# A change to a kernel

A Trainium2 kernel in raw Bass. Each change is traced through the code before it is run; then its result is given, and at the end why.

## The inputs

From the reference program:

~~~python
D_MODEL = 1024
BATCH = 1
SEQ = 1024
DEPTH = 2
DEC_BATCH = 8
DEC_SEQ = 8
PAST_LEN = 1024
PAGE_SIZE = 128
N_A = (DEPTH + 1) // 2
N_C = DEPTH // 2
HD = 64
H_A = (D_MODEL // 2) // HD
KVH = 2
HPG = H_A // KVH
L_CMP = 32
L_SEL = 64
N_SEL = 8
WINDOW = 512
ROPE_THETA = 10000.0
Q_BLOCK = 128
FORCE_BONUS = 1.0e4
NEG_INF = -1.0e30
TINY = 1.0e-30
C_B = D_MODEL // 2
CONV_W = 31
D_C = D_MODEL
POOL_WINDOWS = (2, 4, 8, 16)
N_POOL_GROUPS = 4
G_C = D_C // N_POOL_GROUPS
POOL_HIST = max(POOL_WINDOWS) - 1
D_FF = int(math.ceil(8 * D_MODEL / 3 / 256)) * 256
ALPHA = (2 * DEPTH) ** 0.25
BETA = (8 * DEPTH) ** -0.25
Q_COLS = H_A * HD
KV_COLS = KVH * HD
GATE_COLS = 3 * H_A
IN_A = Q_COLS + 6 * KV_COLS + GATE_COLS + 2 * C_B
OUT_A = Q_COLS + C_B
kernel_name = 'nsa_conformer_pool_deepnorm_step'
~~~

The reference program's inputs, by name, type and shape:

~~~text
x_prompt: float32 [1, 1024, 1024]
x_sample: float32 [8, 8, 1024]
cache_kv: float32 [1, 80, 128, 4, 2, 64]
state_win: float32 [1, 8, 512, 2, 2, 64]
state_conv: float32 [1, 8, 30, 512]
state_pool: float32 [1, 8, 15, 1024]
page_table: int32 [8, 8]
w_in_a: float32 [1, 1024, 2328]
w_cmp_k: float32 [1, 32, 64, 64]
pe_cmp_k: float32 [1, 32, 64]
w_cmp_v: float32 [1, 32, 64, 64]
pe_cmp_v: float32 [1, 32, 64]
conv_w: float32 [1, 31, 512]
conv_b: float32 [1, 512]
conv_ln_g: float32 [1, 512]
conv_ln_b: float32 [1, 512]
w_out_a: float32 [1, 1024, 1024]
w_in_c: float32 [1, 1024, 1024]
w_grp_c: float32 [1, 4, 256, 256]
scale_c: float32 [1, 1024]
w_out_c: float32 [1, 1024, 1024]
ln1_g: float32 [2, 1024]
ln1_b: float32 [2, 1024]
ln2_g: float32 [2, 1024]
ln2_b: float32 [2, 1024]
w1: float32 [2, 1024, 2816]
w3: float32 [2, 1024, 2816]
w2: float32 [2, 2816, 1024]
~~~

## The kernel

This version passes the check below. Parts that the changes do not touch are left out, as marked.

~~~python
from contextlib import ExitStack
import concourse.bass as bass
from concourse import mybir
F32 = mybir.dt.float32
F32R = mybir.dt.float32r
I32 = mybir.dt.int32
ACT = mybir.ActivationFunctionType
ALU = mybir.AluOpType
AX = mybir.AxisListType
P = 128
D = 1024
KT = D // P
NP_TOK = 1024
SB, SS = 8, 8
T = NP_TOK + SB * SS
CH = 364
NCH = 3
TP = CH * NCH
LAST = NP_TOK - 2 * CH
HD, G, R = 64, 2, 4
QT_N = NP_TOK // P
CW = 31
CT = 4
UEP = CW - 1 + NP_TOK
UES = CW - 1 + SS
UEW = UEP + SB * UES
FT = 22
FG = FT // 2
NB = 32
PAGES = 8
JOB = 32
BATCH = 8
NPOOL = 80
BIG = 1.0e30
TINY = 1.0e-30
EPS = 1e-5
SCALE = HD ** -0.5
ALPHA = 4 ** 0.25
TAKEN = -3.0e38
# ... lines 40 to 61 left out
PR_LN = PR_SC + 8
PR_N = PR_LN + 64
AC_CAUS, AC_WM = 0, P
AC_CMA = AC_WM + 640
AC_CMM = AC_CMA + QT_N * NB
AC_SB = AC_CMM + QT_N * NB
AC_N = AC_SB + QT_N * 16
# ... lines 69 to 74 left out
def build(nc, xT, wst, params, consts, att_c, smp_c, cosT, sinT, pe_t, cw_k, cw_v, hist_c, hist_p, invc,
# ... lines 76 to 78 left out
    def place(name, shape, dt, at):
        return nc.alloc_sbuf_tensor_at(name, shape, dt, offset=at)
    def size(*dims):
        n = 4
        for d in dims:
            n *= d
        return -(-n // 32) * 32
    def region(n):
        at = base[0]
        base[0] += n
        return at
    r_x = region(2 * size(KT, TP))
    r_y = region(size(KT, TP))
    r_w = region(3 * size(RING, 1024))
    r_c = region(size(3 * P) + size(PR_N))
    r_f = base[0]
    end = nc.sbuf_usable_end
    XH = place("XH", [P, KT, TP], F32R, r_x)
    XL = place("XL", [P, KT, TP], F32R, r_x + size(KT, TP))
    XHf, XLf = XH[:, :, :].bitcast(F32), XL[:, :, :].bitcast(F32)
# ... lines 99 to 104 left out
    PR = place("PR", [P, PR_N], F32, r_c + size(3 * P))
    ident, ones_d, ones_c = CST[:, 0, :], CST[:, 1, :], CST[:, 2, :]
    QT = place("QT", [P, R, TP], F32, r_y)
    KV4 = place("KV4", [P, 4, TP], F32, r_y + size(R, TP))
    KV2 = place("KV2", [P, 2, TP], F32, r_f)
    CA = place("CA", [P, CT, TP], F32, r_f + size(2, TP))
    r_u = r_f + size(2, TP) + size(CT, TP)
    UE = place("UE", [P, CT, UEW], F32, r_u)
    r_t = r_u + size(CT, UEW)
    COS = place("COS", [P, TP], F32, r_t)
    SIN = place("SIN", [P, TP], F32, r_t + size(TP))
    ROT = place("ROT", [P, TP], F32, r_t + 2 * size(TP))
    SG = place("SG", [P, TP], F32, r_t + 3 * size(TP))
    GT = place("GT", [24, TP], F32, r_t + 3 * size(TP))
    PTAB = place("PTAB", [1, 64], I32, r_t + 4 * size(TP))
# ... lines 120 to 126 stand in the diff
    PG = place("PG", [P, 2, JOB, P], F32, r_x)
    CWK = place("CWK", [P, 32, P], F32, r_x + size(64, P))
    CWV = place("CWV", [P, 32, P], F32, r_x + size(96, P))
    g_bytes = size(16, 256) + size(2, 512) + size(2, 512)
    KVP = [place(f"KVP{i}", [P, 16, 2, P], F32, r_x + i * g_bytes) for i in range(2)]
    KWS = [place(f"KWS{i}", [P, 2, W_HIST], F32, r_x + i * g_bytes + size(16, 256)) for i in range(2)]
    VWS = [place(f"VWS{i}", [P, 2, 4, P], F32, r_x + i * g_bytes + size(16, 256) + size(2, 512)) for i in range(2)]
    VN = place("VN", [SS, 2, SB, P], F32, r_x + 2 * g_bytes)
    VCS = place("VCS", [NB, SB, P], F32, r_x + 2 * g_bytes + size(16, P))
# ... lines 136 to 141 stand in the diff
        a[0] += size(*shape[1:])
        return t
    ATC = scratch("ATC", [P, AC_N])
    KCT = scratch("KCT", [P, NB * (1 + SB)])
    VBD = scratch("VBD", [P, G, R * HD])
# ... lines 147 to 153 stand in the diff
    ST = scratch("ST", [P, 288])
    assert a[0] <= r_t + 3 * size(TP), (a[0], r_t)
    KR = place("KR", [P, 2, NB * (1 + SB)], F32, a[0] - size(288) - size(256) - size(512) - size(1024))
    f = [r_f]
    def ffn_t(name, shape, dt=F32):
# ... lines 159 to 178 left out
    with ctx:
        PS = ctx.enter_context(nc.psum_tensor("PS", [P, 8, 512], F32))
        def sem(name):
            return ctx.enter_context(nc.semaphore(name))
# ... lines 183 to 192 left out
        set_free = {s: [sem(f"set_free_{s}_{q}") for q in range(2)] for s in ("f0", "f1")}
# ... lines 194 to 201 left out
        dv = sem("dv")
# ... lines 203 to 222 left out
        s_pv, s_mixed, s_outT, s_ms = sem("s_pv"), sem("s_mixed"), sem("s_outT"), sem("s_ms")
        ms_hi = sem("ms_hi")
        ln_in, ln_mean, ln_cent, ln_sq = sem("ln_in"), sem("ln_mean"), sem("ln_cent"), sem("ln_sq")
        ln_var, ln_ve, ln_sqrt, ln_norm, ln_hi, ln_x = (sem("ln_var"), sem("ln_ve"), sem("ln_sqrt"), sem("ln_norm"),
                                                 sem("ln_hi"), sem("ln_x"))
# ... lines 228 to 234 stand in the diff
        silu_done = [sem("silu_done0"), sem("silu_done1")]
        ht_done = [sem("ht_done0"), sem("ht_done1")]
        hh_done = [sem("hh_done0"), sem("hh_done1")]
        hl_done = [sem("hl_done0"), sem("hl_done1")]
        y_full = [sem("y_full0"), sem("y_full1")]
# ... lines 240 to 246 left out
        N_PROMPT_UNITS = []
# ... lines 248 to 254 left out
        units = N_PROMPT_UNITS
        first = [min(4, -(-u[5] // 2)) if u[5] > 1 else 1 for u in units]
        t1_upto = [0]
        for u, n in zip(units, first):
            t1_upto.append(t1_upto[-1] + (u[5] > n))
        big = [n for n, u in enumerate(units) if u[2] != "cmp"]
        big_upto = [0]
# ... lines 262 to 267 stand in the diff
            for k, name in enumerate(("vs", "vw")):
                for h in range(2):
                    yield [(kv(name)[:, (4 * h + j) * P:(4 * h + j + 1) * P], P, P) for j in range(4)], \
                        VNAT[:, k, 4 * h:4 * h + 4, :], P
            for k, name in enumerate(("vs", "vw")):
# ... lines 273 to 281 left out
        def page_loads(eng, job, part):
# ... lines 283 to 285 left out
            for i0 in range(0, n, BATCH):
                at = JOB * b + n * part + i0
# ... lines 288 to 292 left out
        def _(sp):
# ... lines 294 to 324 left out
            sp.wait_ge(gated, CT)
# ... lines 326 to 331 left out
            for bb in range(2):
                for g in range(G):
                    for r in range(R):
                        at = 32 * (2 * bb + g) + r * SS
                        sp.dma_start(GNS[at:at + SS, :, :], rows[g, r, bb]).then_inc(g_in, 16)
            sp.wait_ge(conv_step, 2 * CW * CT)
            sp.wait_ge(roped, 6)
            sp.wait_ge(kv_stored, 9 * 16)
            sp.dma_start(ATC[:, :], att_c).then_inc(att_c_loaded, 16)
# ... lines 341 to 367 left out
        def _(pool):
# ... lines 369 to 379 left out
        def _(pe):
# ... lines 381 to 506 left out
            for gi in range(4):
                b2 = gi % 2
                def pairs():
                    for bb in range(2):
                        for g in range(G):
                            j = 2 * bb + g
                            at = NP_TOK + (2 * gi + bb) * SS
                            yield bb, g, slice(32 * j, 32 * j + 32), slice(g * HD, g * HD + HD), \
                                QS[g * HD:g * HD + HD, 2 * gi + bb, :, :].rearrange("p r s -> p (r s)"), at
                if gi:
                    pe.wait_ge(s_ms, gi)
# ... lines 518 to 563 left out
                for bb, g, rows, feat, q, at in pairs():
                    j = 32 * (2 * bb + g)
                    for k in range(8):
                        pe.matmul(PS[rows, 7, 2 * HD:3 * HD], PTB[:, k // 4, (k % 4) * P + j:(k % 4) * P + j + 32],
                                  KVP[b2][:, 8 * bb + k, 1, feat], start=(k == 0), stop=False)
                    mm = pe.matmul(PS[rows, 7, 2 * HD:3 * HD], PTB[0:SS, 0, 4 * P + j:4 * P + j + 32],
                                   VN[:, 0, 2 * gi + bb, feat], start=False, stop=True)
                mm.then_inc(s_pv, 1)
                pe.wait_ge(s_mixed, gi + 1)
# ... lines 573 to 578 stand in the diff
                feat = slice(g * HD, g * HD + HD)
                if n >= 2:
# ... lines 581 to 600 stand in the diff
                    mm = pe.transpose(PS[:, 4, k * P:(k + 1) * P], src[:, k * P:(k + 1) * P], ident)
                mm.then_inc(p_t0, 1)
# ... lines 603 to 608 stand in the diff
            def values(n):
# ... lines 610 to 652 stand in the diff
                    pe.wait_ge(set_free[st][bank_set], use + 1)
                    tile(n, s, bank_set, st)
                def second(n, s, it, last=False):
                    pe.wait_ge(w_split, n + (2 + RING))
                    for q in range(2):
# ... lines 658 to 678 left out
                with pe.Fori(1, FG) as it:
                    at = 6 * it - 2
# ... lines 681 to 704 left out
        def _(act):
# ... lines 706 to 713 left out
            for k in range(KT):
                act.wait_ge(x_loaded, 16 * KT)
                act.activation(XH[:, k, :], XRAW[:, k, :], ACT.Copy).then_inc(x_hi, 1)
            rots = sgs = 0
            act.wait_ge(hist_loaded, 16 * CT)
            for n, name in enumerate(IN_ORDER):
                src = banks(n % 2)
                act.wait_ge(full["in"], n + 1)
                if name in ("ks", "kw") or name[0] == "q":
                    dst = QT[:, int(name[1]), :] if name[0] == "q" else kv(name)
                    act.activation(chunks(dst), src, ACT.Copy).then_inc(rot_full, 1)
# ... lines 725 to 738 left out
                elif name[:2] == "ga":
                    c = int(name[2])
                    act.activation(UE[:, c, CW - 1:CW - 1 + 2 * CH].rearrange("p (c t) -> p c t", c=2), src[:, 0:2, :], ACT.Copy).then_inc(ga_full, 1)
                    act.activation(UE[:, c, CW - 1 + 2 * CH:UEP], src[:, 2, 0:LAST], ACT.Copy).then_inc(ga_full, 1)
                    act.activation(UE[:, c, UEP:].rearrange("p (b u) -> p b u", b=SB)[:, :, CW - 1:],
                                   src[:, 2, LAST:LAST + SB * SS].rearrange("p (b s) -> p b s", b=SB), ACT.Copy).then_inc(ga_full, 1)
                    act.wait_ge(ga_full, 3 * (c + 1))
                elif name == "gl":
                    act.wait_ge(sg_free, CT)
                    act.activation(chunks(GT[0:24, :]), src[0:24], ACT.Sigmoid).then_inc(gl_done, 1)
                    act.wait_ge(gl_done, 1)
                else:
                    act.activation(chunks(kv(name)), src, ACT.Copy).then_inc(kv_evac, 1)
# ... lines 752 to 761 left out
            for n, (srcs, dst, rows) in enumerate(TURNS):
# ... lines 763 to 766 left out
                act.activation(dst, PS[0:rows, 4 + n % 2, 0:4 * P].rearrange("p (j t) -> p j t", j=4), ACT.Copy).then_inc(turned_out, 1)
            act.wait_ge(turned, T_GATE + 1)
            act.activation(GN[:, :, :].rearrange("p i n -> p (i n)"), PS[:, 4 + T_GATE % 2, 0:QT_N * 24], ACT.Copy).then_inc(turned_out, 1)
# ... lines 770 to 776 left out
            act.wait_ge(vbd_in, G * R)
            act.sem_inc(turned_out, 1)
            turn = 0
            for gi in range(4):
                act.wait_ge(s_cexp_in, gi + 1)
                act.activation(ST[:, 32:64], ST[:, 0:32], ACT.Exp, scale=SCALE).then_inc(s_cexp, 1)
# ... lines 783 to 789 left out
                for kind in range(2):
                    act.wait_ge(s_masked, 2 * gi + kind + 1)
                    n = (W_HIST, 8 * P)[kind] + SS
                    act.activation(PB[:, kind, 0:n], PB[:, kind, 0:n], ACT.Exp, bias=ST[:, 200 + kind:201 + kind], scale=SCALE,
                                   accum_out=ST[:, 204 + kind:205 + kind]).then_inc(s_exp, 1)
                    if kind == 0:
# ... lines 796 to 798 left out
                        act.wait_ge(s_pv, 3 * gi + 1)
                        move([(PTB[:, 0, 0:4 * P], PS[:, 6, 0:4 * P])])
                        move([(PTB[0:SS, 0, 4 * P:5 * P], PS[0:SS, 6, 0:P])])
                    else:
                        act.wait_ge(s_pv, 3 * gi + 2)
# ... lines 804 to 823 stand in the diff
                def square(c):
                    act.wait_ge(ln_cent, b + c + 1)
                    act.wait_ge(ln_var, b + c)
                    act.activation(SQ[:, :, :], Y[:, :, c * CH:(c + 1) * CH], ACT.Square).then_inc(ln_sq, 1)
                def root(c):
                    act.wait_ge(ln_ve, b + c + 1)
                    act.activation(RS[:, c % 2, :], RS[:, c % 2, :], ACT.Sqrt).then_inc(ln_sqrt, 1)
                def high(c):
                    for k in range(KT):
                        act.wait_ge(wn_scaled, KT * (b - NCH + c) + k + 1)
                        act.activation(XH[:, k, c * CH:(c + 1) * CH], Y[:, k, c * CH:(c + 1) * CH], ACT.Identity,
                                       bias=PR[:, bias + k:bias + k + 1]).then_inc(wn_hi, 1)
                def whole(c):
                    for k in range(KT):
                        act.wait_ge(wn_scaled if last else wn_lo, KT * ((b - NCH) + c) + k + 1)
                        y = Y[:, k, c * CH:(c + 1) * CH]
                        act.activation(y, y, ACT.Identity, bias=PR[:, bias + k:bias + k + 1]).then_inc(wn_y, 1)
# ... lines 841 to 857 left out
                whole(1)
                high(2)
                whole(2)
            conv_norm()
            act.wait_ge(s_ms, 4)
# ... lines 863 to 891 stand in the diff
                    for q in range(2):
                        act.wait_ge(full[st], it * 4 + (2 * q + 1))
                        if q or not first_pair:
                            act.wait_ge(ht_done[1 - q], it * 1 + q + ht_base[0])
                        act.activation(chunks(SL[:, :]), banks(0), ACT.Silu).then_inc(silu_done[q], 1)
# ... lines 897 to 901 left out
                        act.activation(HH[:, q, :], HT[:, q, :], ACT.Copy).then_inc(hh_done[q], 1)
# ... lines 903 to 910 left out
            act.wait_ge(wn_lo, KT * NCH * 2)
# ... lines 912 to 916 left out
            for m in range(KT):
                src = banks(m % 2)
                act.wait_ge(full["inc"], m + 1)
                act.activation(UP[:, m, PH:PH + 2 * CH].rearrange("p (c t) -> p c t", c=2), src[:, 0:2, :], ACT.Copy).then_inc(up_in, 1)
                act.activation(UP[:, m, PH + 2 * CH:PUP], src[:, 2, 0:LAST], ACT.Copy).then_inc(up_in, 1)
                act.activation(UP[:, m, PUP:].rearrange("p (b u) -> p b u", b=SB)[:, :, PH:],
                               src[:, 2, LAST:LAST + SB * SS].rearrange("p (b s) -> p b s", b=SB), ACT.Copy).then_inc(up_in, 1)
                act.wait_ge(up_in, 5 * m + 3)
                act.sem_inc(free["inc"], 1)
                act.activation(POUT[:, m, 0, :], UP[:, m, NP_TOK:PUP], ACT.Copy).then_inc(up_in, 1)
                act.activation(POUT[:, m, 1:, :], UP[:, m, PUP:].rearrange("p (b u) -> p b u", b=SB)[:, :, SS:], ACT.Copy).then_inc(up_in, 1)
            act.wait_ge(up_in, 5 * KT)
            act.dma_start(poolT, POUT[:, :, :, :]).then_inc(stored, 16)
            for m in range(KT):
                act.wait_ge(d_done, 2 * (m + 1))
                act.wait_ge(full["inc"], KT)
                act.activation(XH[:, m, 0:NP_TOK], UP[:, m, PH:PUP], ACT.Copy).then_inc(dh_done, 1)
                act.activation(XH[:, m, NP_TOK:T].rearrange("p (b s) -> p b s", b=SB),
                               UP[:, m, PUP:].rearrange("p (b u) -> p b u", b=SB)[:, :, PH:], ACT.Copy).then_inc(dh_done, 1)
            for m in range(KT):
                act.wait_ge(full["grp"], 2 * (m // 2) + 2)
                act.activation(chunks(XH[:, m, :]), banks(m % 2), ACT.Identity, scale=PR[:, PR_SC + m:PR_SC + m + 1]).then_inc(zh_done, 1)
# ... lines 939 to 941 left out
            for c in range(NCH):
                act.wait_ge(wn_y, KT * (3 * NCH + c + 1))
                act.dma_start(yT[:, :, c * CH:(c + 1) * CH], Y[:, :, c * CH:(c + 1) * CH]).then_inc(stored, 16)
            act.wait_ge(stored, 16 * (1 + 1 + NCH))
            act.wait_ge(kv_stored, 9 * 16)
        @block.vector
        def _(dve):
            chain = [0]
            def link(ins):
                chain[0] += 1
                ins.then_inc(dv, 1)
                dve.wait_ge(dv, chain[0])
# ... lines 954 to 960 left out
            for k in range(KT):
                dve.wait_ge(x_hi, k + 1)
                dve.tensor_tensor(XL[:, k, :], XRAW[:, k, :], XHf[:, k, :], ALU.subtract).then_inc(x_split, 1)
            dve.wait_ge(c_loaded, 5 * 16)
            rots = [0]
            def rope(dst):
                rots[0] += 1
                dve.wait_ge(rot_full, 5 * rots[0])
                dve.tensor_tensor(dst, dst, COS[:, :], ALU.mult).then_inc(dv, 1)
                dve.tensor_tensor(ROT[:, :], ROT[:, :], SIN[:, :], ALU.mult).then_inc(dv, 1)
                chain[0] += 2
                dve.wait_ge(dv, chain[0])
                dve.tensor_tensor(dst, dst, ROT[:, :], ALU.add).then_inc(roped, 1)
                dve.wait_ge(roped, rots[0])
                dve.sem_inc(rot_free, 1)
            def gate(c):
                dve.wait_ge(sg_full, c + 1)
                dve.wait_ge(ga_full, 3 * (c + 1))
                dve.tensor_tensor(UE[:, c, CW - 1:UEP], UE[:, c, CW - 1:UEP], SG[:, 0:NP_TOK], ALU.mult).then_inc(dv, 1)
                s = UE[:, c, UEP:].rearrange("p (b u) -> p b u", b=SB)[:, :, CW - 1:]
                dve.tensor_tensor(s, s, SG[:, NP_TOK:T].rearrange("p (b s) -> p b s", b=SB), ALU.mult).then_inc(dv, 1)
# ... lines 982 to 985 left out
            def conv(c, taps):
                for j in taps:
                    w = PR[:, PR_CW + c * CW + j:PR_CW + c * CW + j + 1]
                    parts = [(CA[:, c, 0:NP_TOK], UE[:, c, j:j + NP_TOK]),
# ... lines 990 to 1017 left out
            dve.wait_ge(conv_step, 2 * CW * CT)
# ... lines 1019 to 1022 left out
            dve.memset(VBD[:, :, :], 0.0).then_inc(vbd_zero, 1)
# ... lines 1024 to 1028 left out
            for kind in range(2):
                bias = ST[:, 250 + kind:251 + kind]
# ... lines 1031 to 1039 left out
            dve.tensor_tensor(KCT[:, :], KCT[:, :], rotc, ALU.add).then_inc(kct_done, 1)
# ... lines 1041 to 1043 left out
            for gi in range(4):
# ... lines 1045 to 1047 left out
                sc = ST[:, 0:32]
                link(dve.tensor_reduce(ST[:, 190:191], PS[:, 5, 0:NB], AX.X, ALU.max))
                dve.tensor_scalar(sc, PS[:, 5, 0:NB], ST[:, 190:191], None, ALU.subtract).then_inc(s_cexp_in, 1)
# ... lines 1051 to 1053 left out
                dve.tensor_scalar(ST[:, 64:96], ST[:, 32:64], ST[:, 191:192], None, ALU.mult).then_inc(s_pc, 1)
# ... lines 1055 to 1057 left out
                def masked(kind, parts):
# ... lines 1059 to 1061 left out
                    dve.tensor_scalar(ST[:, 200 + kind:201 + kind], ST[:, 194:195], -SCALE, None, ALU.mult).then_inc(s_masked, 1)
# ... lines 1063 to 1085 left out
                dve.scalar_tensor_tensor(out=o, in0=PS[:, 7, 2 * HD:3 * HD], scalar=ST[:, 205:206], in1=o, op0=ALU.mult, op1=ALU.add).then_inc(s_mixed, 1)
                dve.wait_ge(s_outT, gi + 1)
                for g in range(G):
                    for bb in range(2):
                        at = (2 * gi + bb) * SS
                        src = PS[0:HD, 5, 128 + 32 * (2 * bb + g):128 + 32 * (2 * bb + g) + 32]
                        link(dve.tensor_copy(MS[g * HD:(g + 1) * HD, :, at:at + SS], src.rearrange("p (r s) -> p r s", r=R)))
                dve.sem_inc(s_ms, 1)
            def centre(x, nk, b, c):
                dve.wait_ge(ln_mean, b + c + 1)
                mean = PS[:, c:c + 1, 0:CH].to_broadcast([P, nk, CH])
                dve.tensor_tensor(x, x, mean, ALU.subtract).then_inc(ln_cent, 1)
# ... lines 1098 to 1103 stand in the diff
                    dve.tensor_scalar(RSC[:, :], PS[:, 3 + c, 0:CH], EPS, None, ALU.add).then_inc(ln_ve, 1)
                    dve.wait_ge(ln_sqrt, c + 1)
                    link(dve.reciprocal(RSC[:, :], RSC[:, :]))
                    dve.wait_ge(ln_cent, c + 1)
                    link(dve.tensor_tensor(x, x, RSC[:, None, :].to_broadcast([P, CT, CH]), ALU.mult))
                    for k in range(CT):
                        dve.tensor_scalar(x[:, k, :], x[:, k, :], PR[:, PR_CG + k:PR_CG + k + 1], PR[:, PR_CN + k:PR_CN + k + 1],
                                          ALU.mult, ALU.add).then_inc(dv, 1)
# ... lines 1112 to 1119 stand in the diff
                b = NCH * L
                gain, bias = PR_LN + g_at, PR_LN + g_at + KT
                def plus_eps(c):
                    dve.wait_ge(ln_var, b + c + 1)
                    dve.tensor_scalar(RS[:, c % 2, :], PS[:, 3 + c, 0:CH], EPS, None, ALU.add).then_inc(ln_ve, 1)
                def scale(c):
# ... lines 1126 to 1128 left out
                    for k in range(KT):
                        y = Y[:, k, c * CH:(c + 1) * CH]
                        dve.scalar_tensor_tensor(out=y, in0=y, scalar=PR[:, gain + k:gain + k + 1], in1=RS[:, c % 2, :],
                                                 op0=ALU.mult, op1=ALU.mult).then_inc(wn_scaled, 1)
                def low(c):
                    dve.wait_ge(wn_scaled, KT * (b - NCH + c + 1))
                    for k in range(KT):
                        at = slice(c * CH, (c + 1) * CH)
                        dve.wait_ge(wn_hi, KT * (b - NCH + c) + k + 1)
                        dve.scalar_tensor_tensor(out=XL[:, k, at], in0=Y[:, k, at], scalar=PR[:, bias + k:bias + k + 1],
                                                 in1=XHf[:, k, at], op0=ALU.add, op1=ALU.subtract).then_inc(wn_lo, 1)
# ... lines 1140 to 1151 left out
                        scale(c + 1)
            dve.wait_ge(s_exp, 8)
            dve.sem_inc(ln_in, NCH)
            conv_norm()
            dve.wait_ge(ms_hi, 1)
# ... lines 1157 to 1212 stand in the diff
                    dve.wait_ge(p_ot, i)
                dve.wait_ge(p_pv, n + 1)
                o = OC[:, :, g, :]
                t = OTMP[:, :].rearrange("p (r d) -> p r d", r=R)
                def branch(bank, col):
                    return PS[:, bank, col:col + R * HD].rearrange("p (r d) -> p r d", r=R)
                link(dve.tensor_tensor(o, branch(6, 0), gates[:, 0, :, None].to_broadcast([P, R, HD]), ALU.mult))
                link(dve.tensor_tensor(t, branch(6, R * HD), ST[:, 240:244, None].to_broadcast([P, R, HD]), ALU.mult))
# ... lines 1221 to 1246 stand in the diff
                    dve.wait_ge(full[st], m + 1)
                    y = chunks(Y[:, m, :])
                    dve.scalar_tensor_tensor(out=y, in0=y, scalar=ALPHA, in1=banks(m % 2), op0=ALU.mult, op1=ALU.add).then_inc(dv, 1)
                    chain[0] += 1
                    dve.wait_ge(dv, chain[0])
                    dve.sem_inc(free[st], 1)
                dve.sem_inc(ln_in, NCH)
            pairs_done = [0]
            def ffn(st):
                def hidden(it, q):
                    dve.wait_ge(full[st], it * 4 + (2 * q + 2))
                    dve.wait_ge(silu_done[q], it + (1 + pairs_done[0]))
                    dve.tensor_tensor(chunks(HT[:, q, :]), chunks(SL[:, :]), banks(1), ALU.mult).then_inc(ht_done[q], 1)
                    dve.wait_ge(ht_done[q], it + (1 + pairs_done[0]))
                    dve.sem_inc(set_free[st][1], 1)
                def low(it, q):
                    dve.wait_ge(hh_done[q], it + (1 + pairs_done[0]))
                    dve.tensor_tensor(HL[:, q, :], HT[:, q, :], HHf[:, q, :], ALU.subtract).then_inc(hl_done[q], 1)
                def sums(it, first_time, last=False):
                    order = [(m, c) for c in range(NCH) for m in range(KT)] if last else \
                        [(m, c) for m in range(KT) for c in range(NCH)]
                    if first_time:
                        dve.wait_ge(wn_y, KT * NCH * (2 * (pairs_done[0] // FG) + 1))
# ... lines 1270 to 1314 left out
            for m in range(KT):
# ... lines 1316 to 1318 left out
                for s in range(group + 1):
                    dst = SUM[:, s % 2, :]
                    lo = 2 * w - 1
# ... lines 1322 to 1324 left out
                for lo, hi in ((PH, PUP), (PUP + PH, PUW)):
                    dve.scalar_tensor_tensor(out=UP[:, m, lo:hi], in0=src[:, lo:hi], scalar=1.0 / w, in1=UP[:, m, lo:hi],
                                             op0=ALU.mult, op1=ALU.subtract).then_inc(d_done, 1)
                dve.wait_ge(d_done, 2 * m + 2)
            for m in range(KT):
                dve.wait_ge(dh_done, 2 * m + 2)
                link(dve.tensor_tensor(XL[:, m, 0:NP_TOK], UP[:, m, PH:PUP], XHf[:, m, 0:NP_TOK], ALU.subtract))
                dve.tensor_tensor(XL[:, m, NP_TOK:T].rearrange("p (b s) -> p b s", b=SB),
                                  UP[:, m, PUP:].rearrange("p (b u) -> p b u", b=SB)[:, :, PH:],
                                  XHf[:, m, NP_TOK:T].rearrange("p (b s) -> p b s", b=SB), ALU.subtract).then_inc(dl_done, 1)
            for m in range(KT):
                dve.wait_ge(zh_done, m + 1)
                dve.scalar_tensor_tensor(out=chunks(XL[:, m, :]), in0=banks(m % 2), scalar=PR[:, PR_SC + m:PR_SC + m + 1],
                                         in1=chunks(XHf[:, m, :]), op0=ALU.mult, op1=ALU.subtract).then_inc(zl_done, 1)
# ... lines 1339 to 1345 left out
def constants():
# ... lines 1347 to 1361 left out
    kw = np.arange(640)
    wm = np.where((kw[None] > q[:, None]) & (kw[None] <= 512 + q[:, None]), 0, -BIG).astype(f)
    cma, sb = np.zeros((P, QT_N, NB), f), np.zeros((P, QT_N, 16), f)
# ... lines 1365 to 1450 left out
def results(o):
# ... lines 1452 to 1454 left out
    kv = kvT[:4].transpose(2, 0, 1).reshape(TP, 4, G, HD)
    win = kvT[4:].transpose(2, 0, 1).reshape(TP, 2, G, HD)
# ... lines 1457 to 1476 left out
~~~

## The check

Each version is built for the chip and then run in the instruction-level simulator with its race detector on. The run must end, and the outputs must be finite and agree with the reference within bounds. A version can fail by a data race, a semaphore race, a deadlock, NaN or inf, wrong values, a read of memory that it has not written, or a refusal by the build. The simulator fills memory that was never written with NaN and refuses most reads of bytes that still belong to an earlier tile.

## Change 1, to the kernel above

~~~diff
--- before.py
+++ after.py
@@ -120,7 +120,7 @@
     GN = place("GN", [P, QT_N, 24], F32, r_t + 4 * size(TP) + 256)
     GNS = place("GNS", [P, 4, 3], F32, r_t + 4 * size(TP) + 256 + size(QT_N * 24))
     MS = place("MS", [P, R, SB * SS], F32, r_t + 4 * size(TP) + 256 + size(QT_N * 24) + 64)
-    assert 256 + r_t + 4 * size(TP) + 256 + size(QT_N * 24) + 64 + 1024 <= end
+    assert size(P) + r_t + 4 * size(TP) + 256 + size(QT_N * 24) + 64 + 1024 <= end
     def kv(name):
         i = KV_AT[name]
         return KV4[:, i, :] if i < 4 else KV2[:, i - 4, :]
@@ -136,6 +136,18 @@
     SMC = place("SMC", [P, SC_N], F32, r_x + 2 * g_bytes + size(24, P))
     assert 2 * g_bytes + size(24, P) + size(SC_N) <= 2 * size(KT, TP)
     VNAT = place("VNAT", [P, 2, QT_N, P], F32, r_y + size(R, TP))
+    r_xh, r_xl = r_x + size(4, TP), r_x + size(KT, TP) + size(4, TP)
+    QH = place("QH", [P, R, TP], F32R, r_xh)
+    QL = place("QL", [P, R, TP], F32R, r_y)
+    KH2 = place("KH2", [P, 2, TP], F32R, r_xl)
+    KH = [KH2[:, i, :] for i in range(2)]
+    KL = [place("KL0", [P, TP], F32R, r_y + size(R, TP) + size(2, TP)), place("KL1", [P, TP], F32R, r_f)]
+    VH = place("VH", [P, 2, QT_N, P], F32R, r_xl + size(2, TP))
+    VL = place("VL", [P, 2, QT_N, P], F32R, r_y + size(R, TP))
+    KCH = place("KCH", [P, NB], F32R, r_xl + size(2, TP) + size(2 * QT_N, P))
+    KCL = place("KCL", [P, NB], F32R, r_xl + size(2, TP) + size(2 * QT_N, P) + size(NB))
+    assert size(2, TP) + size(2 * QT_N, P) + size(2 * NB) <= size(4, TP)
+    TL = [place("TL0", [P, 1024], F32R, r_f + size(TP)), place("TL1", [P, 1024], F32R, r_t + 3 * size(TP))]
     a = [r_u]
     def scratch(name, shape, dt=F32):
         t = place(name, shape, dt, a[0])
@@ -147,7 +159,9 @@
     QS = scratch("QS", [P, SB, R, SS])
     pb_at = a[0]
     PB = scratch("PB", [P, 2, 1056])
+    TH = place("TH", [P, 2, 8 * P], F32R, a[0])
     PTB = scratch("PTB", [P, 2, 8 * P])
+    PTC = place("PTC", [P, P], F32, r_t + 4 * size(TP) + 256 + size(QT_N * 24) + 64 + 1024)
     SMASK = scratch("SMASK", [P, 1024])
     OC = scratch("OC", [P, R, G, HD])
     OTMP = scratch("OTMP", [P, R * HD])
@@ -228,7 +242,10 @@
         cv_act = sem("cv_act")
         wn_scaled, wn_hi, wn_lo, wn_y = sem("wn_scaled"), sem("wn_hi"), sem("wn_lo"), sem("wn_y")
         p_scores, p_masked, p_exp = sem("p_scores"), sem("p_masked"), sem("p_exp")
-        p_cin, p_cexp = sem("p_cin"), sem("p_cexp")
+        p_cin, p_cexp, p_cpc = sem("p_cin"), sem("p_cexp"), sem("p_cpc")
+        q_hi, q_lo = sem("q_hi"), sem("q_lo")
+        p_h0, p_h1 = sem("p_h0"), sem("p_h1")
+        cv_hi, cv_lo = sem("cv_hi"), sem("cv_lo")
         p_t0, p_t1, p_c0, p_c1 = sem("p_t0"), sem("p_t1"), sem("p_c0"), sem("p_c1")
         p_pv, p_mixed = sem("p_pv"), sem("p_mixed")
         p_ot, p_ohi, p_olo = sem("p_ot"), sem("p_ohi"), sem("p_olo")
@@ -262,6 +279,11 @@
         for u in units:
             big_upto.append(big_upto[-1] + (u[2] != "cmp"))
         last_of = {(u[0], u[1]): n for n, u in enumerate(units)}
+        OUT_AT = 2
+        GU = 1 + 2 * R
+        SPLITS = [(QT[:, r, :], QH[:, r, :], QL[:, r, :]) for r in range(R)] + \
+            [(kv("ks"), KH[0], KL[0][:, :]), (kv("kw"), KH[1], KL[1][:, :]),
+             (KCT[:, 0:NB], KCH[:, :], KCL[:, :]), (VNAT[:, :, :, :], VH[:, :, :, :], VL[:, :, :, :])]
         N_STORES = []
         block = ctx.enter_context(nc.Block())
         def turns():
@@ -573,6 +595,10 @@
                 pe.transpose(PS[0:HD, 5, 128:256], OC[:, 0, 0, :], ident).then_inc(s_outT, 1)
             pe.wait_ge(s_ms, 4)
             conv_norm()
+            def product(out, w, x, start=True, stop=True):
+                pe.matmul(out, w[0], x[0], start=start, stop=False)
+                pe.matmul(out, w[1], x[0], start=False, stop=False)
+                return pe.matmul(out, w[0], x[1], start=False, stop=stop)
             def scores(n):
                 i, g, kind, r, k0, nk = units[n]
                 b = 2 * (n % 2)
@@ -581,20 +607,24 @@
                     pe.wait_ge(p_masked, n - 1)
                 if kind == "cmp":
                     for h in range(R):
-                        mm = pe.matmul(PS[:, b, h * NB:(h + 1) * NB], QT[feat, h, i * P:(i + 1) * P], KCT[feat, 0:NB],
-                                       start=True, stop=True)
+                        q = [t[feat, h, i * P:(i + 1) * P] for t in (QH, QL)]
+                        mm = product(PS[:, b, h * NB:(h + 1) * NB], q, [t[feat, :] for t in (KCH, KCL)])
                 else:
-                    src = kv("ks" if kind == "sel" else "kw")
+                    q = [t[feat, r, i * P:(i + 1) * P] for t in (QH, QL)]
+                    keys = [t[kind == "win"] for t in (KH, KL)]
                     for h in range(-(-nk // 4)):
                         w = min(4, nk - 4 * h) * P
                         at = (k0 + 4 * h) * P
-                        mm = pe.matmul(PS[:, b + h, 0:w], QT[feat, r, i * P:(i + 1) * P], src[feat, at:at + w],
-                                       start=True, stop=True)
+                        mm = product(PS[:, b + h, 0:w], q, [t[feat, at:at + w] for t in keys])
                 mm.then_inc(p_scores, 1)
             def turn_probs(n):
                 i, g, kind, r, k0, nk = units[n]
-                src = ST[:, 0:P] if kind == "cmp" else PB[:, n % 2, :]
-                pe.wait_ge(p_exp, n + 1)
+                if kind == "cmp":
+                    src = ST[:, 0:P]
+                    pe.wait_ge(p_cpc, n // GU + 1)
+                else:
+                    src = PB[:, n % 2, :]
+                    pe.wait_ge(p_exp, big_upto[n + 1])
                 if n >= 1:
                     pe.wait_ge(p_c0, n)
                 for k in range(first[n]):
@@ -603,6 +633,8 @@
                 if nk > first[n]:
                     if t1_upto[n]:
                         pe.wait_ge(p_c1, t1_upto[n])
+                    if outs[0]:
+                        pe.wait_ge(p_olo, outs[0])
                     for k in range(first[n], nk):
                         mm = pe.transpose(PS[:, 5, (k - first[n]) * P:(k - first[n] + 1) * P], src[:, k * P:(k + 1) * P], ident)
                     mm.then_inc(p_t1, 1)
@@ -610,43 +642,46 @@
                 i, g, kind, r, k0, nk = units[n]
                 pe.wait_ge(p_c0, n + 1)
                 if kind == "cmp":
-                    if 2 * i + g:
-                        pe.wait_ge(p_mixed, 2 * i + g)
-                    mm = pe.matmul(PS[:, 6, 0:R * HD], PTB[:, n % 2, 0:P], VBD[:, g, :], start=True, stop=True)
+                    if n // GU:
+                        pe.wait_ge(p_mixed, n // GU)
+                    mm = pe.matmul(PS[:, 6, 0:R * HD], PTC[:, :], VBD[:, g, :], start=True, stop=True)
                 else:
                     out = PS[:, 6, (R + r) * HD:(R + r + 1) * HD] if kind == "win" else PS[:, 7, r * HD:(r + 1) * HD]
-                    v = VNAT[:, 1 if kind == "win" else 0, :, :]
+                    v = 1 if kind == "win" else 0
                     for k in range(nk):
                         if k == first[n]:
                             pe.wait_ge(p_c1, t1_upto[n + 1])
-                        mm = pe.matmul(out, PTB[:, n % 2, k * P:(k + 1) * P], v[:, k0 + k, g * HD:(g + 1) * HD],
-                                       start=(k == 0), stop=(k == nk - 1))
+                        at = slice(k * P, (k + 1) * P)
+                        mm = product(out, (TH[:, n % 2, at], TL[n % 2][:, at]),
+                                     [t[:, v, k0 + k, g * HD:(g + 1) * HD] for t in (VH, VL)], k == 0, k == nk - 1)
                 mm.then_inc(p_pv, 1)
-            def turn_out(i):
+            outs = [0]
+            def turn_out(i, n):
                 pe.wait_ge(p_mixed, 2 * i + 2)
                 if i:
                     pe.wait_ge(p_olo, i)
-                if t1_at:
-                    pe.wait_ge(p_c1, t1_at)
+                if t1_upto[n]:
+                    pe.wait_ge(p_c1, t1_upto[n])
                 for r in range(R):
                     mm = pe.transpose(PS[:, 5, r * P:(r + 1) * P], OC[:, r, :, :].rearrange("p g d -> p (g d)"), ident)
                 mm.then_inc(p_ot, 1)
-            pe.wait_ge(ln_x, NCH)
+                outs[0] += 1
+            pe.wait_ge(q_lo, len(SPLITS))
             scores(0)
             scores(1)
             for n, u in enumerate(units):
-                if u[2] == "win" and u[1] == 0 and u[3] == 0 and u[0]:
-                    t1_at = t1_upto[n]
-                    turn_out(u[0] - 1)
-                    pe.wait_ge(p_olo, u[0])
                 turn_probs(n)
                 if n + 2 < len(units):
                     scores(n + 2)
-                values(n)
-            t1_at = t1_upto[len(units)]
-            turn_out(QT_N - 1)
+                if n:
+                    values(n - 1)
+                if u[0] and n % (2 * GU) == OUT_AT:
+                    turn_out(u[0] - 1, n + 1)
+            values(len(units) - 1)
+            turn_out(QT_N - 1, len(units))
             pe.wait_ge(p_olo, QT_N)
             pe.wait_ge(p_mixed, 2 * QT_N)
+            pe.wait_ge(cv_lo, CT)
             project("out", AT_OUT, KT)
             def ffn(st, layer, n0):
                 def hidden(n, s, bank_set, use):
@@ -804,20 +839,29 @@
                         move([(PTB[:, 0, 0:4 * P], PS[:, 6, 0:4 * P])])
                         move([(PTB[:, 1, 0:4 * P], PS[:, 6, 0:4 * P])])
                         move([(PTB[0:SS, 0, 4 * P:5 * P], PS[0:SS, 6, 0:P])])
+            def split_high(n):
+                src, hi, _ = SPLITS[n]
+                act.activation(hi, src, ACT.Copy).then_inc(q_hi, 1)
             def conv_norm():
+                act.wait_ge(s_ms, 4)
+                act.wait_ge(s_outT, 4)
+                for n in range(R):
+                    split_high(n)
                 for c in range(NCH):
                     act.wait_ge(ln_cent, c + 1)
                     if c:
                         act.wait_ge(ln_var, c)
                     act.activation(SQC[:, :, :], CA[:, :, c * CH:(c + 1) * CH], ACT.Square).then_inc(ln_sq, 1)
+                    split_high(R + c)
+                split_high(R + 3)
                 for c in range(NCH):
                     x = CA[:, :, c * CH:(c + 1) * CH]
                     act.wait_ge(ln_ve, c + 1)
                     act.activation(RSC[:, :], RSC[:, :], ACT.Sqrt).then_inc(ln_sqrt, 1)
+                for c in range(NCH):
+                    x = CA[:, :, c * CH:(c + 1) * CH]
                     act.wait_ge(ln_norm, c + 1)
                     act.activation(x, x, ACT.Silu).then_inc(cv_act, 1)
-                    act.wait_ge(cv_act, c + 1)
-                    act.activation(XH[:, 4:8, c * CH:(c + 1) * CH], x, ACT.Copy).then_inc(ln_hi, 1)
             def wide_norm(L, g_at, last=False):
                 b = NCH * L
                 bias = PR_LN + g_at + KT
@@ -863,29 +907,39 @@
             act.activation(XH[:, 0:4, NP_TOK:T], MS[:, :, :], ACT.Copy).then_inc(ms_hi, 1)
             def exps(n):
                 i, g, kind, r, k0, nk = units[n]
-                if kind == "cmp":
-                    act.wait_ge(p_cin, 2 * i + g + 1)
-                    act.activation(ST[:, 0:P], ST[:, 0:P], ACT.Exp, scale=SCALE).then_inc(p_cexp, 1)
-                    act.wait_ge(p_cexp, 2 * i + g + 1)
+                act.wait_ge(p_masked, n + 1)
+                at = 208 + 8 * (n // GU % 2) + 4 * (kind == "sel") + r
+                act.activation(PB[:, n % 2, 0:nk * P], PB[:, n % 2, 0:nk * P], ACT.Exp, bias=ST[:, 224 + n % 2:225 + n % 2],
+                               scale=SCALE, accum_out=ST[:, at:at + 1]).then_inc(p_exp, 1)
+            def cmp_exps(n):
+                act.wait_ge(p_cin, n // GU + 1)
+                act.activation(ST[:, 0:P], ST[:, 0:P], ACT.Exp, scale=SCALE).then_inc(p_cexp, 1)
+            def high(n):
+                if units[n][2] == "cmp":
                     return
-                act.wait_ge(p_masked, n + 1)
-                at = 208 + 4 * (kind == "sel") + r
-                act.activation(PB[:, n % 2, 0:nk * P], PB[:, n % 2, 0:nk * P], ACT.Exp, bias=ST[:, 220 + n % 2:221 + n % 2],
-                               scale=SCALE, accum_out=ST[:, at:at + 1]).then_inc(p_exp, 1)
+                act.wait_ge(p_t0, n + 1)
+                if n >= 2:
+                    act.wait_ge(p_pv, n - 1)
+                act.activation(TH[:, n % 2, 0:first[n] * P], PS[:, 4, 0:first[n] * P], ACT.Copy).then_inc(p_h0, 1)
+                if units[n][5] > first[n]:
+                    act.wait_ge(p_t1, t1_upto[n + 1])
+                    act.activation(TH[:, n % 2, first[n] * P:units[n][5] * P], PS[:, 5, 0:(units[n][5] - first[n]) * P],
+                                   ACT.Copy).then_inc(p_h1, 1)
             def out_high(i):
                 act.wait_ge(p_ot, i + 1)
                 act.activation(XH[:, 0:4, i * P:(i + 1) * P], PS[:, 5, :].rearrange("p (r q) -> p r q", r=R), ACT.Copy).then_inc(p_ohi, 1)
-            exps(0)
+            cmp_exps(0)
             for n, u in enumerate(units):
-                if n + 1 < len(units):
+                high(n)
+                if n + 1 < len(units) and units[n + 1][2] != "cmp":
                     exps(n + 1)
-                if u[2] == "win" and u[1] == 0 and u[3] == 0 and u[0]:
+                if n + 2 < len(units) and units[n + 2][2] == "cmp":
+                    cmp_exps(n + 2)
+                if u[0] and n % (2 * GU) == OUT_AT:
                     out_high(u[0] - 1)
-                if u[5] > first[n]:
-                    act.wait_ge(p_t1, t1_upto[n + 1])
-                    if n >= 2:
-                        act.wait_ge(p_pv, n - 1)
-                    act.activation(PTB[:, n % 2, first[n] * P:u[5] * P], PS[:, 5, 0:(u[5] - first[n]) * P], ACT.Copy).then_inc(p_c1, 1)
+            act.wait_ge(p_pv, len(units))
+            for c in range(CT):
+                act.activation(XH[:, 4 + c, :], CA[:, c, :], ACT.Copy).then_inc(cv_hi, 1)
             out_high(QT_N - 1)
             def ffn(st):
                 def pair(it, first_pair):
@@ -1098,6 +1152,9 @@
             def conv_norm():
                 for c in range(NCH):
                     centre(CA[:, :, c * CH:(c + 1) * CH], CT, 0, c)
+                for n, (src, hi, lo) in enumerate(SPLITS):
+                    dve.wait_ge(q_hi, n + 1)
+                    dve.tensor_tensor(lo, src, hi.bitcast(F32), ALU.subtract).then_inc(q_lo, 1)
                 for c in range(NCH):
                     x = CA[:, :, c * CH:(c + 1) * CH]
                     dve.wait_ge(ln_var, c + 1)
@@ -1112,8 +1169,6 @@
                     chain[0] += CT
                     dve.wait_ge(dv, chain[0])
                     dve.sem_inc(ln_norm, 1)
-                    dve.wait_ge(ln_hi, c + 1)
-                    dve.tensor_tensor(XL[:, 4:, c * CH:(c + 1) * CH], x, XHf[:, 4:, c * CH:(c + 1) * CH], ALU.subtract).then_inc(ln_x, 1)
             def wide_centre(L, c):
                 centre(Y[:, :, c * CH:(c + 1) * CH], KT, NCH * L, c)
             def wide_norm(L, g_at, started=False, last=False):
@@ -1157,56 +1212,75 @@
             link(dve.tensor_tensor(XL[:, 0:4, NP_TOK:T], MS[:, :, :], XHf[:, 0:4, NP_TOK:T], ALU.subtract))
             link(dve.memset(XH[:, 0:4, T:TP].bitcast(F32), 0.0))
             link(dve.memset(XL[:, 0:4, T:TP].bitcast(F32), 0.0))
+            def cmp_probs(n):
+                i, m = units[n][0], n // GU
+                b = 2 * (n % 2)
+                dve.wait_ge(p_scores, n + 1)
+                sc = ST[:, 0:P].rearrange("p (r n) -> p r n", r=R)
+                cma = ATC[:, AC_CMA + i * NB:AC_CMA + (i + 1) * NB]
+                cmm = ATC[:, AC_CMM + i * NB:AC_CMM + (i + 1) * NB]
+                if m:
+                    dve.wait_ge(p_t0, n - GU + 1)
+                dve.tensor_tensor(sc, PS[:, b, 0:P].rearrange("p (r n) -> p r n", r=R),
+                                  cma[:, None, :].to_broadcast([P, R, NB]), ALU.add).then_inc(p_masked, 1)
+                dve.wait_ge(p_masked, n + 1)
+                link(dve.tensor_reduce(ST[:, 128:132], sc, AX.X, ALU.max))
+                dve.tensor_tensor(sc, sc, ST[:, 128:132, None].to_broadcast([P, R, NB]), ALU.subtract).then_inc(p_cin, 1)
+                dve.wait_ge(p_cexp, m + 1)
+                link(dve.tensor_tensor(sc, sc, cmm[:, None, :].to_broadcast([P, R, NB]), ALU.mult))
+                link(dve.tensor_reduce(ST[:, 128:132], sc, AX.X, ALU.add))
+                link(dve.tensor_scalar(ST[:, 128:132], ST[:, 128:132], TINY, None, ALU.max))
+                link(dve.reciprocal(ST[:, 128:132], ST[:, 128:132]))
+                dve.tensor_tensor(sc, sc, ST[:, 128:132, None].to_broadcast([P, R, NB]), ALU.mult).then_inc(p_cpc, 1)
+                dve.wait_ge(p_cpc, m + 1)
+            def select(n):
+                i = units[n][0]
+                link(dve.tensor_reduce(ST[:, 136:152], ST[:, 0:P].rearrange("p (r b t) -> p b r t", r=R, t=2), AX.XY, ALU.add))
+                link(dve.tensor_tensor(ST[:, 136:152], ST[:, 136:152], ATC[:, AC_SB + i * 16:AC_SB + (i + 1) * 16], ALU.add))
+                link(dve.max(ST[:, 152:160], ST[:, 136:152]))
+                link(dve.match_replace(ST[:, 160:176], ST[:, 152:160], ST[:, 136:152], TAKEN))
+                link(dve.tensor_scalar(ST[:, 160:176], ST[:, 160:176], TAKEN, -1.0, ALU.is_equal, ALU.add))
+                w = 2 * (i + 1)
+                link(dve.tensor_scalar(SMASK[:, 0:w * 64].rearrange("p (b t) -> p b t", t=64),
+                                       ST[:, 160:160 + w, None].to_broadcast([P, w, 64]), BIG, None, ALU.mult))
+                d = SMASK[:, i * P:(i + 1) * P]
+                link(dve.tensor_tensor(d, d, ATC[:, AC_CAUS:AC_CAUS + P], ALU.add))
             def mask(n):
                 i, g, kind, r, k0, nk = units[n]
                 b = 2 * (n % 2)
                 dve.wait_ge(p_scores, n + 1)
-                if kind == "cmp":
-                    m = 2 * i + g
-                    sc = ST[:, 0:P].rearrange("p (r n) -> p r n", r=R)
-                    cma = ATC[:, AC_CMA + i * NB:AC_CMA + (i + 1) * NB]
-                    cmm = ATC[:, AC_CMM + i * NB:AC_CMM + (i + 1) * NB]
-                    if n:
-                        dve.wait_ge(p_t0, n)
-                    dve.tensor_tensor(sc, PS[:, b, 0:P].rearrange("p (r n) -> p r n", r=R),
-                                      cma[:, None, :].to_broadcast([P, R, NB]), ALU.add).then_inc(p_masked, 1)
-                    dve.wait_ge(p_masked, n + 1)
-                    link(dve.tensor_reduce(ST[:, 128:132], sc, AX.X, ALU.max))
-                    dve.tensor_tensor(sc, sc, ST[:, 128:132, None].to_broadcast([P, R, NB]), ALU.subtract).then_inc(p_cin, 1)
-                    dve.wait_ge(p_cexp, m + 1)
-                    link(dve.tensor_tensor(sc, sc, cmm[:, None, :].to_broadcast([P, R, NB]), ALU.mult))
-                    link(dve.tensor_reduce(ST[:, 128:132], sc, AX.X, ALU.add))
-                    link(dve.tensor_scalar(ST[:, 128:132], ST[:, 128:132], TINY, None, ALU.max))
-                    link(dve.reciprocal(ST[:, 128:132], ST[:, 128:132]))
-                    dve.tensor_tensor(sc, sc, ST[:, 128:132, None].to_broadcast([P, R, NB]), ALU.mult).then_inc(p_exp, 1)
-                    dve.wait_ge(p_exp, n + 1)
-                    link(dve.tensor_reduce(ST[:, 136:152], ST[:, 0:P].rearrange("p (r b t) -> p b r t", r=R, t=2), AX.XY, ALU.add))
-                    link(dve.tensor_tensor(ST[:, 136:152], ST[:, 136:152], ATC[:, AC_SB + i * 16:AC_SB + (i + 1) * 16], ALU.add))
-                    link(dve.max(ST[:, 152:160], ST[:, 136:152]))
-                    link(dve.match_replace(ST[:, 160:176], ST[:, 152:160], ST[:, 136:152], TAKEN))
-                    link(dve.tensor_scalar(ST[:, 160:176], ST[:, 160:176], TAKEN, -1.0, ALU.is_equal, ALU.add))
-                    w = 2 * (i + 1)
-                    link(dve.tensor_scalar(SMASK[:, 0:w * 64].rearrange("p (b t) -> p b t", t=64),
-                                           ST[:, 160:160 + w, None].to_broadcast([P, w, 64]), BIG, None, ALU.mult))
-                    d = SMASK[:, i * P:(i + 1) * P]
-                    link(dve.tensor_tensor(d, d, ATC[:, AC_CAUS:AC_CAUS + P], ALU.add))
-                    return
                 if n >= 2:
                     dve.wait_ge(p_t0, n - 1)
                     if t1_upto[n - 1]:
                         dve.wait_ge(p_t1, t1_upto[n - 1])
+                dve.wait_ge(p_masked, n)
                 w = nk * P
                 msk = SMASK[:, 0:w] if kind == "sel" else ATC[:, AC_WM + 640 - w:AC_WM + 640]
-                parts = [(0, min(w, 512))] + ([(512, w)] if w > 512 else [])
                 src = PS[:, b, 0:w] if w <= 512 else PS[:, b:b + 2, :].rearrange("p a t -> p (a t)")[:, 0:w]
                 link(dve.tensor_tensor_reduce(PB[:, n % 2, 0:w], src, msk, 1.0, -3.0e38, ALU.add, ALU.max, ST[:, 230:231]))
-                dve.tensor_scalar(ST[:, 220 + n % 2:221 + n % 2], ST[:, 230:231], -SCALE, None, ALU.mult).then_inc(p_masked, 1)
-                dve.wait_ge(p_masked, n + 1)
-            def mix(i, g):
+                dve.tensor_scalar(ST[:, 224 + n % 2:225 + n % 2], ST[:, 230:231], -SCALE, None, ALU.mult).then_inc(p_masked, 1)
+            def low(n):
+                if units[n][2] == "cmp":
+                    dve.wait_ge(p_t0, n + 1)
+                    if n:
+                        dve.wait_ge(p_pv, n - GU + 1)
+                    dve.tensor_copy(PTC[:, :], PS[:, 4, 0:P]).then_inc(p_c0, 1)
+                    return
+                dve.wait_ge(p_h0, big_upto[n + 1])
+                dve.tensor_tensor(TL[n % 2][:, 0:first[n] * P], PS[:, 4, 0:first[n] * P],
+                                  TH[:, n % 2, 0:first[n] * P].bitcast(F32), ALU.subtract).then_inc(p_c0, 1)
+                if units[n][5] > first[n]:
+                    at = slice(first[n] * P, units[n][5] * P)
+                    dve.wait_ge(p_h1, t1_upto[n + 1])
+                    dve.tensor_tensor(TL[n % 2][:, at], PS[:, 5, 0:at.stop - at.start],
+                                      TH[:, n % 2, at].bitcast(F32), ALU.subtract).then_inc(p_c1, 1)
+            def mix(m):
+                i, g = m // G, m % G
                 n = last_of[(i, g)]
+                den = ST[:, 208 + 8 * (m % 2):216 + 8 * (m % 2)]
                 gates = GN[:, i, g * 12:(g + 1) * 12].rearrange("p (r b) -> p b r", b=3)
-                dve.wait_ge(p_exp, n + 1)
-                link(dve.reciprocal(ST[:, 240:248], ST[:, 208:216]))
+                dve.wait_ge(p_exp, big_upto[n + 1])
+                link(dve.reciprocal(ST[:, 240:248], den))
                 link(dve.tensor_tensor(ST[:, 240:244], ST[:, 240:244], gates[:, 2, :], ALU.mult))
                 link(dve.tensor_tensor(ST[:, 244:248], ST[:, 244:248], gates[:, 1, :], ALU.mult))
                 if i and g == 0:
@@ -1221,26 +1295,30 @@
                 link(dve.tensor_tensor(o, o, t, ALU.add))
                 link(dve.tensor_tensor(t, branch(7, 0), ST[:, 244:248, None].to_broadcast([P, R, HD]), ALU.mult))
                 dve.tensor_tensor(o, o, t, ALU.add).then_inc(p_mixed, 1)
-                dve.wait_ge(p_mixed, 2 * i + g + 1)
+                dve.wait_ge(p_mixed, m + 1)
             def out_low(i):
                 dve.wait_ge(p_ohi, i + 1)
                 dve.tensor_tensor(XL[:, 0:4, i * P:(i + 1) * P], PS[:, 5, :].rearrange("p (r q) -> p r q", r=R),
                                   XHf[:, 0:4, i * P:(i + 1) * P], ALU.subtract).then_inc(p_olo, 1)
-            mask(0)
+            dve.wait_ge(q_lo, len(SPLITS))
+            cmp_probs(0)
+            select(0)
             for n, u in enumerate(units):
-                if n and u[2] == "cmp":
-                    mix(*units[n - 1][:2])
                 if n + 1 < len(units) and units[n + 1][2] != "cmp":
                     mask(n + 1)
-                if u[2] == "win" and u[1] == 0 and u[3] == 0 and u[0]:
+                low(n)
+                if n and u[2] == "cmp":
+                    mix(n // GU - 1)
+                if n + 1 < len(units) and units[n + 1][2] == "cmp":
+                    select(n + 1)
+                if n + 2 < len(units) and units[n + 2][2] == "cmp":
+                    cmp_probs(n + 2)
+                if u[0] and n % (2 * GU) == OUT_AT:
                     out_low(u[0] - 1)
-                dve.wait_ge(p_t0, n + 1)
-                if n >= 2:
-                    dve.wait_ge(p_pv, n - 1)
-                dve.tensor_copy(PTB[:, n % 2, 0:first[n] * P], PS[:, 4, 0:first[n] * P]).then_inc(p_c0, 1)
-                if n + 1 < len(units) and units[n + 1][2] == "cmp":
-                    mask(n + 1)
-            mix(QT_N - 1, G - 1)
+            mix(G * QT_N - 1)
+            for c in range(CT):
+                dve.wait_ge(cv_hi, c + 1)
+                dve.tensor_tensor(XL[:, 4 + c, :], CA[:, c, :], XHf[:, 4 + c, :], ALU.subtract).then_inc(cv_lo, 1)
             out_low(QT_N - 1)
             def residual(st, ln):
                 for m in range(KT):
~~~

### Trace

1. The hunks in order.
- The end-of-memory assert changes 256 to `size(P)`.
- New places are QH, QL, KH2, KL, VH, VL, KCH, KCL and TL.
- TH is laid over PTB, and PTC sits after MS.
- New semaphores are p_cpc, q_hi, q_lo, p_h0, p_h1, cv_hi and cv_lo.
- New names are OUT_AT, GU and SPLITS.
- PE gets `product`, new scores, `turn_probs` (banks 4, 5), `values` one unit late (banks 6, 7) and `turn_out` (bank 5).
- ACT gets splits in `conv_norm`, separate sqrt and Silu loops, `high`, `cmp_exps` and late CA copies.
- DVE gets low halves, `cmp_probs`, `select`, `mask`, `low`, `mix(m)` and late XL writes.

2. Bytes in r_x and r_y. size(TP)=4368, size(4,TP)=17472, size(KT,TP)=34944. QH covers r_x+17472..34944, which is XH[4:8]; `out_high` writes XH[0:4], below it. r_xl is r_x+52416: KH2 takes 8736, VH 8192, KCH and KCL 128 each. That is 17184 of 17472. QL lies exactly on QT and VL exactly on VNAT. KL0 is KV4 slot 2 and KL1 is KV2 slot 0. `KV_AT` is left out, but VNAT covers slots 0 and 1 and `kvT[:4]`/`kvT[4:]` put the window pair in KV2, so ks and kw fit those slots.

3. TL0 is r_f+4368, 4096 bytes, before CA at r_f+8736: the vw slot. TL1 is the SG/GT slot, 4096 of 4368, above the scratch limit `r_t + 3 * size(TP)`. Scratch sums to 5632+1152+2048+1024+8448+8192+4096+2048+1024+1152=34816, against 21728+13104=34832. TH is 8192 bytes, the same as PTB.

4. Total space. MS ends 1024 after its start and PTC needs 512, which the assert now covers. RING and PR_N are left out, so no exact total exists. Growth is 256 bytes over the old assert. With RING 3 and about 204 parameter columns, the end is near 212080 against about 208 KiB, if the base is 0. That is plausible, not proven.

5. Are old r_x readers finished when QH is written? ACT waits `s_ms` 4 and `s_outT` 4. DVE increments s_ms after linked copies that follow the last PE sample products. This closes KVP, KWS, VN and SMC. The in-place low writes over ks must follow the stores: SP waits kv_stored 9*16 before loading ATC. The DVE wait on that load is in left-out lines.

6. `conv_norm` cycle? ACT does q_hi 1..4, square(0), q_hi 5, square(1) after ln_var 1, q_hi 6, square(2), q_hi 7, q_hi 8. DVE finishes all three centres before it waits q_hi, so PE and ACT can progress. The sqrt loop waits ln_ve 1, 2, 3; DVE passes ln_sqrt c+1 and rewrites RSC only after linked reads. The Silu loop needs only ln_norm. No cycle.

7. PE now starts on `q_lo` 8, earlier than ln_x. DVE still has to read variance banks 3, 4, 5. scores(0) writes bank 0. scores(1) is a win unit with i=0 and nk=1, so only h=0 and bank 2. Banks 0..2 were read by the centres before q_lo. The next PE step, turn_probs(0) in bank 4, waits `p_cpc` 1, which DVE gives after conv_norm. The early start closes there; the bank 3 use of later scores comes after it too.

8. First trips. cmp_probs(0): p_scores 1, p_masked 1, p_cin 1, p_cexp 1, p_cpc 1. PE n=0 turns ST into bank 4, then issues scores(2) with p_masked 1. DVE mask(1) gives 2, low(0) copies PTC and gives p_c0 1. ACT exps(1) gives p_exp 1=big_upto[2]. PE n=1 waits p_exp 1 and p_c0 1, issues scores(3) with p_masked 2, then values(0) on p_c0 1. ACT high(2) needs p_pv 1, which this trip provides.

9. Middle trip, n=7 to 10. DVE n=7: mask(8) gives p_masked 9, low(7), cmp_probs(9) waits p_scores 10. PE issues scores(9) in trip 7 with p_masked 8. ACT does high(7), exps(8), cmp_exps(9). DVE n=8 runs low(8), select(9). DVE n=9 runs mask(10), low(9), mix(0), which waits p_pv 9. PE trip 9 needs p_c0 9, p_cpc 2, and p_masked 10 for scores(11), all given, then values(8) makes p_pv 9. values(9) in trip 10 waits p_mixed 1. No cycle, and banks 6 and 7 are not overwritten before the mix.

10. Reuse of TH and TL. high(n) waits p_pv n-1, so values(n-2) is done; low(n) inherits this through `p_h0` at big_upto[n+1]. values reads after p_c0 n+1 and, past first[n], p_c1 at t1_upto[n+1]. PTC is rewritten after p_pv n-GU+1, so values(0) precedes low(9). ACT's high(n) and DVE's low(n) never read bank 4 or 5 together, because of p_h0 and p_h1.

11. PB and ST. mask(n) waits p_t0 n-1 and the matching p_t1, so the transposes of n-2 are done. Denominators take 208..223, biases 224 and 225, the maximum 230, reciprocals 240..247: disjoint. mix(m) reads one half while m+1 fills the other. The half is reused at m+2, whose mask follows mix(m) on DVE. cmp_probs(18) waits p_t0 10 before changing ST 0:128; select(9) was earlier on DVE.

12. Output turn, n=20. PE: turn_probs(20), scores(22) with p_masked 21, values(19), then turn_out with p_mixed 2 and p_c1 t1_upto[21]. DVE gives these in mix(1) at n=18 and low(20). ACT out_high and DVE out_low come after high(20) and low(20). Later second halves in bank 5 wait `p_olo` outs[0]=1. OC is rewritten by mix(2) at n=27, after p_ot 1.

13. Last trip, n=143. values(143) makes p_pv 144. mix(15) makes p_mixed 16. ACT waits `p_pv` 144 before overwriting QH through XH[4:8]; DVE waits cv_hi before overwriting KH2 and VH. turn_out(7) waits p_olo 7 and p_mixed 16. project waits p_olo 8 and `cv_lo` 4.

14. Does the late CA read on ACT follow its Silu write now that the cv_act wait is gone? The ms_hi copy comes after the Silus on ACT, whose queue the Trainium skill calls strict FIFO. The skill's PSUM page says ScalarE's queue is strict FIFO but warns that a same-engine dependency with no wait can read stale data when adjacent; here hundreds of instructions intervene, and ms_hi passes to DVE, then PE, then back by p_pv. It closes if a later completion covers the Silus. Whether left-out lines load something over CA after p_mixed cannot be read.

15. Operands and values. Matmul pairs are F32R with F32R; PTC with VBD is F32 with F32. `product` adds hi·hi, lo·hi and hi·lo, with start only on the first, and groups in a bank run one after another. Key index 0 is ks and 1 is kw; values use 0 for sel and 1 for win. The dropped lo·lo term is tiny.

16. Weighing. No printed line yields a failure. The riskiest new access is CA held until the end and read by ACT into XH[4:8]; `act.wait_ge(p_pv, len(units))` closes the overwrite and, through ms_hi, orders the Silu. Space and waits in left-out lines remain. The forecast is a pass.

Verdict before the run: it passes the check (chance of passing: 80 in 100).

### Result

The version passed the check.

## Why change 1 passed

A near version failed with a data race:

~~~text
RaceCondition: Single-core race (core 0)
WRITE(ST_107) without proper synchronization with prior op READ(ST_107) which is DVE instruction #484, but this WRITE is only synchronized with DVE instructions through #483.
Prior Instruction I-14539 : DVE TensorScalarPtr wait:S[dv]>=163 out=[dt.float32@ST_107_set+225:[[288, 128], [1, 1]]] in=[dt.float32@ST_107_set+230:[[288, 128], [1, 1]], -0.125] op0=AluOpType.mult reverse0=False op1=AluOpType.bypass reverse1=False apply_transpose=False is_tensor_scalar_addr=False is_scalar_tensor_tensor=False is_tensor_tensor_scan=False negate_second_output=False  update:S[p_masked]++1
[cut]
~~~

From that version to this one:

~~~diff
--- before.py
+++ after.py
@@ -1254,4 +1254,5 @@
                     if t1_upto[n - 1]:
                         dve.wait_ge(p_t1, t1_upto[n - 1])
+                dve.wait_ge(p_masked, n)
                 w = nk * P
                 msk = SMASK[:, 0:w] if kind == "sel" else ATC[:, AC_WM + 640 - w:AC_WM + 640]
~~~

The easiest place to break is column 230 of `ST`, the one scratch cell that every `mask(n)` shares. `tensor_tensor_reduce(... ST[:, 230:231])` writes the row maximum there, and the following `dve.tensor_scalar(ST[:, 224 + n % 2:225 + n % 2], ST[:, 230:231], -SCALE, ...)` reads it and raises `p_masked`. The change removes the old `dve.wait_ge(p_masked, n + 1)` after that read. The bias column alternates with n % 2, but column 230 does not.

The remaining waits in `mask(n)` on `p_t0` at n - 1 and on `p_t1` cover unit n - 2 at best. `dve.wait_ge(p_masked, n)` closes the gap: each unit raises `p_masked` once, in order, so n means that unit n - 1 has finished its read.

The near version lacks only this line. Its message names I-14539, reading `ST` at +230 and updating `p_masked`, as DVE instruction #484, while a later write is synchronized only through #483. The write is cut; it is likely the next unit's `tensor_tensor_reduce`.

The rule, that program order on DVE does not order a write after an earlier read, comes from the message. The Trainium skill's VectorE page states only the read-after-write case. Behaviour on a chip: not run.

The trace in hindsight. The forecast was right, but no step reached the access that the near version got wrong. Step 11 came closest: it found the columns "disjoint" in space, which is true, and did not ask how column 230 is reused from one unit to the next. Step 16 ranked `CA` as the riskiest access instead.

Some steps hold something false. Step 14 says that "The skill's PSUM page" warns about same-engine dependencies; that page gives the strict FIFO queues, and the stale-read warning stands on the VectorE page. Steps 2 and 3 take `size(TP)` as 4368, but `size` rounds up to a multiple of 32, so it is 4384. `TL0` therefore starts at r_f+4384 and ends at r_f+8480, still before `CA`, and the scratch limit is 21728+13152=34880, which leaves 64 bytes and not 16. The estimate in step 4 uses the same value and is low by at least 64 bytes. No conclusion changes.

The pass settles, for this check only, the space doubt of step 4, which rested on guesses for RING and PR_N, and the left-out waits and loads of steps 5 and 14. The slot layout in step 2 was inferred from a left-out `KV_AT`.

To carry over. When a same-engine wait after a read is removed to let VectorE run ahead, check every scratch column that is not double-buffered, and find the wait that orders its next write after that read.
